# A change to a kernel

A Trainium2 kernel in raw Bass for eight cores. Each change is traced through the code before it is run; then its result is given, and at the end why.

## The reference

~~~python
import jax, jax.numpy as jnp
from jax import lax
import numpy as np
D_MODEL = 1024
BATCH = 4
SEQ = 8192
DEPTH = 2
CHUNK = 64
Q_BLOCK = 128
FOX_HEADS = 8
FOX_HEAD_DIM = 64
FOX_WIDTH = FOX_HEADS * FOX_HEAD_DIM
CONV_WIDTH = 512
CONV_K = 3
EVEN_IN = 3 * FOX_WIDTH + FOX_HEADS + 3 * CONV_WIDTH
EVEN_MIX = FOX_WIDTH + CONV_WIDTH
GMLP_BLOCK = 128
GMLP_GROUPS = 8
GMLP_WIDTH = D_MODEL
GMLP_GROUP_DIM = GMLP_WIDTH // GMLP_GROUPS
FFN_HIDDEN = -(-8 * D_MODEL // (3 * 256)) * 256
ALPHA = (2.0 * DEPTH) ** 0.25
BETA = (8.0 * DEPTH) ** -0.25
N_EVEN = (DEPTH + 1) // 2
N_ODD = DEPTH // 2
LN_EPS = 1e-5
kernel_name = "fox_shortconv_gmlp_deepnorm_trunk"
def layer_norm(x, g, b):
    xf = x.astype(jnp.float32)
    mu = jnp.mean(xf, axis=-1, keepdims=True)
    var = jnp.mean(jnp.square(xf - mu), axis=-1, keepdims=True)
    return ((xf - mu) * lax.rsqrt(var + LN_EPS) * g + b).astype(x.dtype)
def forgetting_attention(q, k, v, log_f):
    bsz, s_len, h, dh = q.shape
    nb = s_len // Q_BLOCK
    c = jnp.cumsum(log_f, axis=1).transpose(0, 2, 1)
    kh = k.transpose(0, 2, 1, 3)
    vh = v.transpose(0, 2, 1, 3)
    qb = q.reshape(bsz, nb, Q_BLOCK, h, dh).transpose(1, 0, 3, 2, 4)
    cb = c.reshape(bsz, h, nb, Q_BLOCK).transpose(2, 0, 1, 3)
    pos = jnp.arange(s_len)
    posb = pos.reshape(nb, Q_BLOCK)
    scale = dh ** -0.5
    def block(args):
        q_blk, c_blk, p_blk = args
        s = jnp.einsum('bhqd,bhkd->bhqk', q_blk, kh,
                       preferred_element_type=jnp.float32) * scale
        s = s + c_blk[..., :, None] - c[..., None, :]
        s = jnp.where(p_blk[:, None] >= pos[None, :], s, -jnp.inf)
        p = jax.nn.softmax(s, axis=-1)
        return jnp.einsum('bhqk,bhkd->bhqd', p.astype(vh.dtype), vh)
    o = lax.map(block, (qb, cb, posb))
    return o.transpose(1, 0, 3, 2, 4).reshape(bsz, s_len, h * dh)
def short_conv_mixer(h, b_gate, c_gate, conv_w):
    s_len = h.shape[1]
    z = c_gate * h
    zp = jnp.pad(z, ((0, 0), (CONV_K - 1, 0), (0, 0)))
    y = conv_w[0] * zp[:, 0:s_len]
    for i in range(1, CONV_K):
        y = y + conv_w[i] * zp[:, i:i + s_len]
    return b_gate * y
def fox_conv_mixer(x, w_in, b_f, conv_w, w_out):
    bsz, s_len, _ = x.shape
    proj = x @ w_in
    cuts = np.cumsum([FOX_WIDTH, FOX_WIDTH, FOX_WIDTH, FOX_HEADS, CONV_WIDTH, CONV_WIDTH]).tolist()
    q, k, v, f_logit, b_gate, c_gate, h = jnp.split(proj, cuts, axis=-1)
    log_f = jax.nn.log_sigmoid((f_logit + b_f).astype(jnp.float32))
    heads = (bsz, s_len, FOX_HEADS, FOX_HEAD_DIM)
    attn = forgetting_attention(q.reshape(heads), k.reshape(heads), v.reshape(heads), log_f)
    conv = short_conv_mixer(h, b_gate, c_gate, conv_w)
    return jnp.concatenate([attn.astype(x.dtype), conv], axis=-1) @ w_out
def gmlp_mixer(x, w_in, v_ln_g, v_ln_b, w_s, b_s, w_out):
    bsz, s_len, _ = x.shape
    uv = jax.nn.gelu(x @ w_in, approximate=False)
    u, v = jnp.split(uv, 2, axis=-1)
    v = layer_norm(v, v_ln_g, v_ln_b)
    nc = s_len // GMLP_BLOCK
    vb = v.reshape(bsz, nc, GMLP_BLOCK, GMLP_GROUPS, GMLP_GROUP_DIM)
    chunk_id = jnp.arange(GMLP_BLOCK) // CHUNK
    mask = chunk_id[None, :] <= chunk_id[:, None]
    w = jnp.where(mask[None], w_s, jnp.zeros((), w_s.dtype))
    s = jnp.einsum('gij,bcjgd->bcigd', w, vb) + b_s.T[None, None, :, :, None]
    return (u * s.reshape(bsz, s_len, GMLP_WIDTH)) @ w_out
def swiglu(x, w_in, w_out):
    gate, up = jnp.split(x @ w_in, 2, axis=-1)
    return (jax.nn.silu(gate) * up) @ w_out
def setup_inputs(seed: int = 0) -> dict:
    key = jax.random.key(seed)
    ks = jax.random.split(key, 20)
    nrm = jax.random.normal
    f32 = jnp.float32
    return {
        "x": nrm(ks[0], (BATCH, SEQ, D_MODEL), f32),
        "even_w_in": nrm(ks[1], (N_EVEN, D_MODEL, EVEN_IN), f32) * D_MODEL ** -0.5,
        "even_b_f": jax.random.uniform(ks[2], (N_EVEN, FOX_HEADS), f32, 1.0, 5.0),
        "even_conv_w": nrm(ks[3], (N_EVEN, CONV_K, CONV_WIDTH), f32) * CONV_K ** -0.5,
        "even_w_out": nrm(ks[4], (N_EVEN, EVEN_MIX, D_MODEL), f32) * (EVEN_MIX ** -0.5 * BETA),
        "odd_w_in": nrm(ks[5], (N_ODD, D_MODEL, 2 * GMLP_WIDTH), f32) * D_MODEL ** -0.5,
        "odd_v_ln_g": 1.0 + 0.1 * nrm(ks[6], (N_ODD, GMLP_WIDTH), f32),
        "odd_v_ln_b": 0.1 * nrm(ks[7], (N_ODD, GMLP_WIDTH), f32),
        "odd_w_s": nrm(ks[8], (N_ODD, GMLP_GROUPS, GMLP_BLOCK, GMLP_BLOCK), f32) * GMLP_BLOCK ** -0.5,
        "odd_b_s": 1.0 + 0.1 * nrm(ks[9], (N_ODD, GMLP_GROUPS, GMLP_BLOCK), f32),
        "odd_w_out": nrm(ks[10], (N_ODD, GMLP_WIDTH, D_MODEL), f32) * (GMLP_WIDTH ** -0.5 * BETA),
        "mix_ln_g": 1.0 + 0.1 * nrm(ks[11], (DEPTH, D_MODEL), f32),
        "mix_ln_b": 0.1 * nrm(ks[12], (DEPTH, D_MODEL), f32),
        "ffn_w_in": nrm(ks[13], (DEPTH, D_MODEL, 2 * FFN_HIDDEN), f32) * D_MODEL ** -0.5,
        "ffn_w_out": nrm(ks[14], (DEPTH, FFN_HIDDEN, D_MODEL), f32) * (FFN_HIDDEN ** -0.5 * BETA),
        "ffn_ln_g": 1.0 + 0.1 * nrm(ks[15], (DEPTH, D_MODEL), f32),
        "ffn_ln_b": 0.1 * nrm(ks[16], (DEPTH, D_MODEL), f32),
    }
def reference(x, even_w_in, even_b_f, even_conv_w, even_w_out, odd_w_in, odd_v_ln_g,
              odd_v_ln_b, odd_w_s, odd_b_s, odd_w_out, mix_ln_g, mix_ln_b, ffn_w_in,
              ffn_w_out, ffn_ln_g, ffn_ln_b):
    for layer in range(DEPTH):
        i = layer // 2
        if layer % 2 == 0:
            m = fox_conv_mixer(x, even_w_in[i], even_b_f[i], even_conv_w[i], even_w_out[i])
        else:
            m = gmlp_mixer(x, odd_w_in[i], odd_v_ln_g[i], odd_v_ln_b[i], odd_w_s[i],
                           odd_b_s[i], odd_w_out[i])
        x = layer_norm(ALPHA * x + m, mix_ln_g[layer], mix_ln_b[layer])
        x = layer_norm(ALPHA * x + swiglu(x, ffn_w_in[layer], ffn_w_out[layer]),
                       ffn_ln_g[layer], ffn_ln_b[layer])
    return x
~~~

## The kernel

This version passes the check below. Parts that the changes do not touch are left out, as marked.

~~~python
import numpy as np
from contextlib import ExitStack
import concourse.bass as bass
import concourse.mybir as mybir
from concourse.bass_utils import run_bass_kernel_spmd
F32 = mybir.dt.float32
BF16 = mybir.dt.bfloat16
AF = mybir.ActivationFunctionType
ALU = mybir.AluOpType
D = 1024
KC = 8
SEQ = 8192
# ... lines 13 to 23 left out
class Tile:
    def __init__(self, S, ap, lo, hi, name):
# ... lines 26 to 31 left out
        S.tiles.append(self)
    def k(self, *sub):
        return ('T', self.id) + sub
# ... lines 35 to 38 left out
class Sched:
# ... lines 40 to 46 left out
    def claim(self, key, deps):
        t = self.tiles[key[1]]
        t.keys.add(key)
        for o in self.tiles:
            if o is t or o.hi <= t.lo or o.lo >= t.hi or not o.keys:
                continue
            o.dead = True
            for k in o.keys:
                w = self.last_writer.get(k)
                if w is not None:
# ... lines 57 to 63 left out
    def add(self, eng, fns, reads=(), writes=(), dkey=None):
# ... lines 65 to 69 left out
        op.is_dma = dkey is not None
# ... lines 71 to 86 left out
        for k in writes:
# ... lines 88 to 90 left out
            if w is not None:
# ... lines 92 to 98 left out
        deps.pop(id(op), None)
        op.deps = list(deps.values())
        for r in reads:
            rd = self.readers.setdefault(r, {'eng': {}, 'dma': []})
            if op.is_dma:
                rd['dma'].append(op)
# ... lines 105 to 110 left out
        self.ops[eng].append(op)
        return op
    def emit(self, stack):
# ... lines 114 to 137 left out
        def run_engine(e, eng):
            waited = {}
            for op in self.ops[e]:
# ... lines 141 to 161 left out
                if (not op.is_dma) and op.sig is not None:
# ... lines 163 to 189 left out
def build():
# ... lines 191 to 230 left out
    with st:
        arena = st.enter_context(nc.sbuf_tensor("arena", [128, AW], F32))
        bpairs = [st.enter_context(nc.psum_tensor(f"bpair{i}", [128, 1024], F32)) for i in range(4)]
        banks = [bpairs[i // 2][:, (i % 2) * 512:(i % 2 + 1) * 512] for i in range(8)]
        S = Sched(nc)
        rot = {'n': 0, 'set': list(range(8))}
        def nb():
# ... lines 238 to 255 left out
        lnscr = [dict(st=C.t(12, 'st', 2), mv=C.t(2, 'mv', 2), ve=C.t(1, 've', 2), rs=C.t(1, 'rs', 2), nb=C.t(1, 'nb', 2)) for _ in range(8)]
# ... lines 257 to 267 left out
        A = Area(XT0, XT0 + 4 * 2048)
# ... lines 269 to 274 left out
        A = Area(R0, R0 + 14848)
# ... lines 276 to 282 left out
        A = Area(R0 + 14848, AW)
# ... lines 284 to 301 left out
        A = Area(R0 + 14848, R0 + 29696)
# ... lines 303 to 307 left out
        RB = R0
        W1s = [[Tile(S, arena, RB + 32256 + i * 1024, RB + 32256 + (i + 1) * 1024, 'W1r') for i in range(3)] for _ in range(2)]
        gbv = Tile(S, arena, RB + 34304, RB + 35328, 'gbv')
        def ffn_areas():
            A = Area(RB, RB + 11264)
            W2 = [A.t(512, 'W2') for _ in range(NJ)]
            A = Area(RB + 11264, RB + 16896)
            aTt = [A.t(2816, 'aTt') for _ in range(2)]
            A = Area(RB + 16896, RB + 24064)
# ... lines 317 to 319 left out
            A = Area(RB + 29696, RB + 32256)
# ... lines 321 to 325 left out
        A = Area(RB, RB + 16896)
# ... lines 327 to 330 left out
        vs = [A.t(1024, 'vs') for _ in range(3)]
        wsT = A.t(512, 'wsT')
        xb3 = [A.t(512, 'xb3') for _ in range(2)]
        vln = [Tile(S, arena, RB + 22016 + i * 512, RB + 22016 + (i + 1) * 512, 'vln') for i in range(4)]
# ... lines 335 to 340 left out
        def w_load(tl, src, dk, after=()):
# ... lines 342 to 345 left out
        def xo_load(t, after=()):
# ... lines 347 to 389 left out
        def group(lhs, rhs, reads, rows=128):
            for k0 in range(0, KC, CH):
                yield CH
                if k0 == 0:
                    bk, bkk = nb()
# ... lines 395 to 438 left out
        def q_groups(t):
# ... lines 440 to 443 left out
            for hp in range(4):
                bk, bkk = yield from group(lambda kc: Wq[kc].b[:, hp * 128:(hp + 1) * 128], lambda kc: x3[:, kc, :], xk + [w.k() for w in Wq])
                for o in range(2):
                    S.add('dve', lambda e, bk=bk, o=o, hp=hp: e.tensor_scalar(out=q3[0:64, 2 * hp + o, :], in0=bk[o * 64:(o + 1) * 64, :], scalar1=0.125, scalar2=None, op0=ALU.mult),
# ... lines 448 to 452 left out
        def gates_a(t):
            f, c = f64[t % 2], cs[t % 2]
            S.add('act', lambda e: e.activation(out=f.f[0:64, :], in_=f.f[0:64, :], func=AF.Exp, scale=-1.0), reads=[f.k()], writes=[f.k()])
            S.add('act', lambda e: e.activation(out=f.f[0:64, :], in_=f.f[0:64, :], func=AF.Ln, bias=1.0, scale=1.0), reads=[f.k()], writes=[f.k()])
            S.add('dve', lambda e: e.tensor_tensor_scan(out=c.f[0:64, :], data0=onesf.f[0:64, :], data1=f.f[0:64, :], initial=0.0, op0=ALU.mult, op1=ALU.add),
                  reads=[f.k(), onesf.k()], writes=[c.k()])
        def gates_b(t):
            c, kp, qp = cs[t % 2], kparts[t % 2], qparts[t % 2]
            o3 = ordm.f[0:64, :].rearrange("p (m q) -> p m q", m=2)
            bk, bkk = nb()
# ... lines 463 to 471 left out
            S.add('dve', lambda e: e.tensor_scalar(out=q3[0:64, :, :], in0=k3[0:64, :, :], scalar1=-1.0, scalar2=None, op0=ALU.mult), reads=[kp.k(r) for r in range(3)], writes=[qp.k()])
# ... lines 473 to 480 left out
        def proj(t):
            if t == 0:
                x3 = XO[0].b3(8, 512)
                kb = [nb() for _ in range(4)]
                vb = [nb() for _ in range(4)]
# ... lines 486 to 494 left out
            elif t == 1:
# ... lines 496 to 524 left out
        def drain(n):
            while deferred and n > 0:
                deferred.pop(0)[1]()
                n -= 1
        def drain_tag(tag):
            while any(d[0] == tag for d in deferred):
                deferred.pop(0)[1]()
        def halo():
            for cc in range(4):
                for (off_, nm) in ((512, 'c'), (1024, 'h')):
                    yield 1
                    bx, bxk = nb()
# ... lines 537 to 540 left out
                    else:
                        S.add('dve', lambda e, bx=bx, cc=cc: e.tensor_tensor(out=zhalo.f3(4, 64)[:, cc, :], in0=bx[:, 0:64], in1=chl.f[:, 0:64], op=ALU.mult),
                              reads=[bxk, chl.k()], writes=[zhalo.k(cc)])
        def conv(t, ccs=(0, 1, 2, 3), hooks=None):
            x3, xk = src_of(t, 0)
            wk = [w.k() for w in Wbch]
            cs_ = cst[t % 2]
            for cc in ccs:
# ... lines 549 to 563 left out
                S.add('dve', lambda e, bh=bh, z3=z3, i=i: e.tensor_tensor(out=z3[:, :, 2:130], in0=bh.rearrange("p (b t) -> p b t", b=4),
                                                                          in1=ctm[i].f.rearrange("p (b t) -> p b t", b=4), op=ALU.mult),
# ... lines 566 to 568 left out
                def tap0(cc=cc, i=i, y3=y3, z3=z3, zk=zk):
                    S.add('dve', lambda e: e.tensor_scalar(out=y3, in0=z3[:, :, 0:128], scalar1=cw.f[:, cc * 3:cc * 3 + 1], scalar2=None, op0=ALU.mult), reads=zk, writes=[ytm[i].k()])
                def tap(kk, cc=cc, i=i, y3=y3, z3=z3, zk=zk):
                    S.add('dve', lambda e: e.scalar_tensor_tensor(out=y3, in0=z3[:, :, kk:kk + 128], scalar=cw.f[:, cc * 3 + kk:cc * 3 + kk + 1], in1=y3, op0=ALU.mult, op1=ALU.add),
                          reads=zk + [ytm[i].k()], writes=[ytm[i].k()])
                def gate(cc=cc, i=i):
                    S.add('dve', lambda e: e.tensor_tensor(out=cs_.b3(4, 512)[:, cc, :], in0=btm[i].f, in1=ytm[i].f, op=ALU.mult), reads=[btm[i].k(), ytm[i].k()], writes=[cs_.k(cc)])
                    if cc == 3:
                        S.add('sp', lambda e: e.dma_start(out=mixT_s[512:1024, t * 512:(t + 1) * 512].rearrange("(c p) t -> p c t", p=128), in_=cs_.b3(4, 512)),
                              reads=[cs_.k(c) for c in range(4)], writes=[('mixc', t)], dkey=('cst', t % 2))
                for fn in (tap0, lambda tap=tap: tap(1), lambda tap=tap: tap(2), gate):
                    deferred.append((tag, fn))
            if ccs[-1] == 3 and t + 4 < 8:
                xo_load(t + 4)
        def stats(z, zk, step=0, sc=None):
            if step < 2:
                sc = lnscr[ln_ctr[0] % 8]
                ln_ctr[0] += 1
            stt, mv, ve, rs = sc['st'], sc['mv'], sc['ve'], sc['rs']
            if step < 2:
                S.add('dve', lambda e: e.bn_stats(out=stt.f[:, 0:6], in_=z[:, 0:512]), reads=[zk], writes=[stt.k(0)])
            if step == 1:
                return sc
            S.add('dve', lambda e: e.bn_stats(out=stt.f[:, 6:12], in_=z[:, 512:1024]), reads=[zk], writes=[stt.k(1)])
            S.add('dve', lambda e: e.bn_aggr(out=mv.f[:, 0:2], in_=stt.f[:, 0:12]), reads=[stt.k(0), stt.k(1)], writes=[mv.k()])
            S.add('dve', lambda e: e.tensor_scalar(out=ve.f[:, 0:1], in0=mv.f[:, 1:2], scalar1=EPS, scalar2=None, op0=ALU.add), reads=[mv.k()], writes=[ve.k()])
            S.add('pool', lambda e: e.tensor_tensor(out=rs.f[:, 0:1], in0=ve.f[:, 0:1], in1=mhalf.f[:, 0:1], op=ALU.pow), reads=[ve.k(), mhalf.k()], writes=[rs.k()])
            return sc
        class LNOut:
            def __init__(self, Z, xb, gb, res_s, res_key, out_s, out_key, XTd, lag):
# ... lines 599 to 601 left out
                self.pend = []
                self.stores = []
                self.nl = 0
            def load(self):
                g = self.nl
                if g >= 32:
                    return
                self.nl += 1
                z = self.Z[g % len(self.Z)]
                rk = [] if self.res_key is None else [(self.res_key, g)]
                S.add('sp', lambda e: e.dma_start(out=z.f, in_=self.res_s[g * 128:(g + 1) * 128, :]), reads=rk, writes=[z.k()], dkey=('Zl', z.lo))
            def half(self, g, hf, bk, bkk):
                z = self.Z[g % len(self.Z)]
                S.add('dve', lambda e: e.scalar_tensor_tensor(out=z.f[:, hf * 512:(hf + 1) * 512], in0=z.f[:, hf * 512:(hf + 1) * 512], scalar=ALPHA, in1=bk,
                                                              op0=ALU.mult, op1=ALU.add), reads=[bkk, z.k()], writes=[z.k()])
            def post(self, g):
                for p in self.pieces(g):
                    p()
            def pieces(self, g):
                z = self.Z[g % len(self.Z)]
                sc = {}
                return [lambda: sc.update(stats(z.f, z.k(), 1)), lambda: stats(z.f, z.k(), 2, sc), lambda: self.gain(g, z, sc['mv']), lambda: self.bias(g, z, sc['rs'])]
            def gain(self, g, z, mv):
                S.add('dve', lambda e: e.scalar_tensor_tensor(out=z.f, in0=z.f, scalar=mv.f[:, 0:1], in1=self.gb[0].f, op0=ALU.subtract, op1=ALU.mult),
                      reads=[z.k(), mv.k(), self.gb[0].k()], writes=[z.k()])
            def bias(self, g, z, rs):
                S.add('dve', lambda e: e.scalar_tensor_tensor(out=z.f, in0=z.f, scalar=rs.f[:, 0:1], in1=self.gb[1].f, op0=ALU.mult, op1=ALU.add),
                      reads=[z.k(), rs.k(), self.gb[1].k()], writes=[z.k()])
                self.stores.append(g)
                if self.XTd is not None:
                    xb = self.xb[g % len(self.xb)]
                    S.add('pool', lambda e: e.tensor_copy(out=xb.b, in_=z.f), reads=[z.k()], writes=[xb.k()])
                    self.pend.append(g)
            def store(self):
                if self.stores:
                    g = self.stores.pop(0)
                    z = self.Z[g % len(self.Z)]
                    S.add('sp', lambda e: e.dma_start(out=self.out_s[g * 128:(g + 1) * 128, :], in_=z.f), reads=[z.k()], writes=[(self.out_key, g)], dkey=('Zs', z.lo))
            def transpose(self):
                g = self.pend.pop(0)
                t, b = g // 4, g % 4
                xb = self.xb[g % len(self.xb)]
                dst = self.XTd[t]
                S.add('sp', lambda e: e.dma_start_transpose(dst.b3(8, 512)[:, :, b * 128:(b + 1) * 128], xb.b), reads=[xb.k()], writes=[dst.k(b)], dkey=('xT', xb.lo))
            def tick(self):
                if len(self.pend) > self.lag:
                    self.transpose()
            def flush(self):
                while self.stores:
                    self.store()
                while self.pend:
# ... lines 653 to 665 left out
        def out_start():
# ... lines 667 to 669 left out
            ln1.load()
# ... lines 671 to 673 left out
        def out_block(g):
# ... lines 675 to 677 left out
            ln1.load()
# ... lines 679 to 683 left out
            p = ln1.pieces(g)
            for fn in p[:3] + [lambda: (p[3](), ln1.store())]:
                deferred.append((('ln', g % 3), fn))
# ... lines 687 to 732 left out
        def o_finish(qt, h):
# ... lines 734 to 744 left out
            def fin():
                S.add('dve', lambda e: e.tensor_tensor(out=os_[lo:lo + 64, h // 2, :], in0=o.f[lo:lo + 64, :], in1=rc.f[lo:lo + 64, :], op=ALU.mult),
# ... lines 747 to 750 left out
            for i in range(4):
                deferred.append((tag, lambda i=i: rec(i)))
            deferred.append((tag, fin))
        def pv(k):
# ... lines 755 to 762 left out
            for ab in range(2):
                j = ab * 4 + i
                fns.append(mm(bo[:, c0:512], vseg[sl].b3(8, 128)[:, j, :], pT[k % 3].b3(2, 512)[:, ab, c0:512], first and ab == 0, last and ab == 1))
# ... lines 766 to 768 left out
        def logits(idx):
# ... lines 770 to 781 left out
            for ab in range(2):
                fns.append(mm(bp[:, ab * 512 + c0:(ab + 1) * 512], kseg[sl].b[0:70, (ab * 4 + i) * 128:(ab * 4 + i + 1) * 128],
                              q3[0:70, h, c0:512], True, not diag))
                if diag:
                    fns.append(mm(bp[:, ab * 512 + c0:ab * 512 + c0 + 128], identb.b, maskb.b[:, ab * 128:(ab + 1) * 128], False, True))
# ... lines 787 to 797 left out
        for ph in range(7):
# ... lines 799 to 802 left out
            for _ in range(phase_steps[ph]):
# ... lines 804 to 811 left out
                else:
                    ending = at_edge(k, False)
                    while not done and (grp['open'] if ending else bal > 0):
                        r = next(fil, None)
                        if r is None:
# ... lines 817 to 831 left out
        def ffn_in(L, X, F, tail, hook):
            ctr = [0, 0]
            held = [None]
            def unit(j, t):
# ... lines 836 to 839 left out
                bg, bgk = nb()
                bu, buk = nb()
# ... lines 842 to 852 left out
                S.add('dve', lambda e: e.tensor_tensor(out=at.b[:, hf * 512:(hf + 1) * 512], in0=bu, in1=sgt.b, op=ALU.mult),
# ... lines 854 to 857 left out
                elif hf == 1:
# ... lines 859 to 864 left out
                        for jj in ([2] if j == 1 else [3, 4] if j == 2 else [j + 2]):
                            if jj < NJ:
                                w1_load(L, jj)
                    hook(j)
                if (j, t) in tail:
                    tail[(j, t)]()
                unit(j, t)
        def w2_loads(L, F):
            return [lambda k=k: S.add('pool', lambda e: e.dma_start(out=F['W2'][k].b, in_=ffn_w2[L, k * 128:(k + 1) * 128, :]),
                                      writes=[F['W2'][k].k()], dkey=('w2', k % 4)) for k in range(NJ)]
        JS = 18
        def a_load(F, tt_, part):
            sl = tt_ % 2
            lo, hi = (0, JS) if part == 0 else (JS, NJ)
            a3 = F['aTt'][sl].b3(NJ, 256)
            S.add('sp', lambda e: e.dma_start(out=a3[:, lo:hi, :], in_=aT_s[lo * 128:hi * 128, tt_ * 256:(tt_ + 1) * 256].rearrange("(k p) t -> p k t", p=128)),
                  reads=[('aT', j, tt_ // 2) for j in range(lo, hi)], writes=[F['aTt'][sl].k(part)], dkey=('aTt', sl, part))
        def ffn_out(F, ln, hook):
            for tt_ in range(16):
                if tt_ + 1 < 16 and tt_ >= 1:
                    a_load(F, tt_ + 1, 0)
                    a_load(F, tt_ + 1, 1)
                at = F['aTt'][tt_ % 2]
                a3 = at.b3(NJ, 256)
                def part(bk, bkk, b, hf, p):
                    lo, hi = ((0, JS), (JS, NJ))[p]
                    S.add('pe', [mm(bk, a3[:, c, b * 128:(b + 1) * 128], F['W2'][c].b[:, hf * 512:(hf + 1) * 512], c == 0, c == NJ - 1) for c in range(lo, hi)],
                          reads=[at.k(p)] + [F['W2'][c].k() for c in range(lo, hi)], writes=[bkk])
                held = {}
                if tt_ == 0:
                    for p in range(2):
                        for b in range(2):
                            for hf in range(2):
                                if p == 0:
                                    held[b, hf] = nb()
                                part(*held[b, hf], b, hf, p)
                for b in range(2):
                    g = 2 * tt_ + b
                    hook(g)
                    ln.store()
                    ln.load()
                    for hf in range(2):
                        if tt_ == 0:
                            bk, bkk = held[b, hf]
                        else:
                            bk, bkk = nb()
                            part(bk, bkk, b, hf, 0)
                            part(bk, bkk, b, hf, 1)
                        ln.half(g, hf, bk, bkk)
                    ln.post(g)
                    ln.tick()
        def ffn_hooks(L, F, g_row, b_row, ln, extra):
            todo = w2_loads(L, F)
            def hook(j):
                for _ in range(2):
                    if todo and j >= 1:
                        todo.pop(0)()
                if j == 12:
                    load_gb(F['gb'], g_row, b_row, ('gbf', L))
                if j >= 13 and extra:
                    extra.pop(0)()
                if j == 20:
                    ln.load()
                    ln.load()
                    a_load(F, 0, 0)
                if j == 21:
                    a_load(F, 1, 0)
            return hook
        ln2 = LNOut(F0['Z'], F0['xb'], F0['gb'], x1_s, 'x1', x2_s, 'x2', X2, 1)
        wuv_todo = [lambda k=k: S.add('pool', lambda e: e.dma_start(out=Wuv[k].b, in_=w_in1[k * 128:(k + 1) * 128, :]),
                                      writes=[Wuv[k].k()], dkey=('wuv', k % 4)) for k in range(8)]
        early = wuv_todo[0:5]
        late = wuv_todo[5:]
        def last_out(g):
            run(out_block(g))
            drain(99)
        tail0 = {jt: (lambda i=i: last_out(28 + i)) for i, jt in enumerate([(0, 4), (0, 5), (0, 6), (1, 0)])}
        tail0.update({(1, 3): ln1.transpose, (1, 5): ln1.transpose})
        ffn_in(0, X1, F0, tail0, ffn_hooks(0, F0, ffn_g[0:1, :], ffn_b[0:1, :], ln2, early))
        assert not ln1.pend and not ln1.stores
# ... lines 945 to 951 stand in the diff
                ld(wsTf.k(), wsTf.f, wsT_d, 'c20')
                ld(rows.k('v'), rows.f[0:1, :], vln_b, 'c21')
                ld(rows.k('s'), rows.f[32:33, :], b_s, 'c22')
        ffn_out(F0, ln2, hook_c1)
        ln2.store()
        for k in range(8):
            w_load(Wo1[k], w_out1[k * 128:(k + 1) * 128, :], ('wo', k % 4))
        load_gb(gb1, mix_g[1:2, :], mix_b[1:2, :], 'gb1')
        def spatial_consts():
            S.add('dve', lambda e: e.tensor_copy(out=wsT.b, in_=wsTf.f), reads=[wsTf.k()], writes=[wsT.k()])
            S.add('dve', lambda e: e.memset(wsT.b3(8, 128)[64:128, :, 0:64], 0.0), reads=[wsT.k()], writes=[wsT.k()])
            S.add('dve', lambda e: e.memset(bL.f, 0.0), writes=[bL.k()] + [bL.k(r) for r in range(6)])
            S.add('dve', lambda e: e.memset(bR.f, 0.0), writes=[bR.k()] + [bR.k(r) for r in range(6)])
            hi_, lo_, rh, rl = parts
            S.add('dve', lambda e: e.memset(hi_.b[64:65, :], 1.0), writes=[hi_.k('1')])
            def split(p, src, sk, hi_, lo_, sl, key):
                S.add('dve', lambda e: e.tensor_copy(out=hi_.b[p:p + 1, sl], in_=src), reads=[sk], writes=[hi_.k(key)])
                S.add('dve', lambda e: e.tensor_tensor(out=lo_.b[p:p + 1, sl], in0=src, in1=hi_.b[p:p + 1, sl], op=ALU.subtract), reads=[sk, hi_.k(key)], writes=[lo_.k(key)])
            split(0, rows.f[0:1, :], rows.k('v'), hi_, lo_, slice(0, D), 'v')
            split(32, rows.f[32:33, :], rows.k('s'), hi_, lo_, slice(0, D), 's')
            for hf in range(2):
                bk, bkk = nb()
                S.add('pe', [mm(bk, onesb.b, wsT.b[:, hf * 512:(hf + 1) * 512], True, True)], reads=[onesb.k(), wsT.k()], writes=[bkk])
                split(0, bk[0:1, :], bkk, rh, rl, slice(hf * 512, (hf + 1) * 512), hf)
            for i, (tl, r, src, p, ks) in enumerate(((bL, 4, hi_, 64, '1'), (bL, 5, hi_, 64, '1'), (bL, 0, hi_, 0, 'v'), (bL, 1, hi_, 0, 'v'), (bL, 2, lo_, 0, 'v'), (bL, 3, lo_, 0, 'v'), (bR, 4, hi_, 32, 's'), (bR, 5, lo_, 32, 's'),
                                                     (bR, 0, rh, 0, (0, 1)), (bR, 1, rl, 0, (0, 1)), (bR, 2, rh, 0, (0, 1)), (bR, 3, rl, 0, (0, 1)))):
# ... lines 978 to 989 stand in the diff
                    bk, bkk = nb()
                    S.add('pe', [mm(bk, x3[:, kc, b * 128:(b + 1) * 128], Wuv[kc].b[:, 1024 + hf * 512:1024 + (hf + 1) * 512], kc == 0, kc == 7) for kc in range(KC)],
                          reads=[X2[t].k(b)] + [w.k() for w in Wuv], writes=[bkk])
# ... lines 993 to 1016 stand in the diff
                    bk, bkk = nb()
                    fns = []
                    for q in range(4):
                        g = hf * 4 + q
                        fns.append(mm(bk[:, q * 128:(q + 1) * 128], bL.b[:, g * 128:(g + 1) * 128], bR.b[:, g * 128:(g + 1) * 128], True, False))
                        fns.append(mm(bk[:, q * 128:(q + 1) * 128], vln[b].b[:, g * 128:(g + 1) * 128], wsT.b3(8, 128)[:, g, :], False, True))
                    S.add('pe', fns, reads=[vln[b].k(), wsT.k()] + [x.k(r) for x in (bL, bR) for r in range(6)], writes=[bkk])
                    S.add('dve', lambda e, bk=bk, hf=hf, b=b: e.tensor_tensor(out=g3[:, hf * 4:(hf + 1) * 4, b * 128:(b + 1) * 128],
# ... lines 1025 to 1063 stand in the diff
        a_load(F1, 1, 1)
        ffn_out(F1, ln4, lambda g: None)
        ln4.flush()
        S.emit(st)
    return nc
def make_in_maps(inputs):
    f = lambda a: np.ascontiguousarray(np.asarray(a, dtype=np.float32))
    x = f(inputs["x"])
    shared = {
        "w_in0": f(inputs["even_w_in"][0]),
        "b_f": f(inputs["even_b_f"][0]).reshape(8, 1),
        "cwl": f(np.asarray(inputs["even_conv_w"][0]).reshape(3, 4, 128).transpose(2, 1, 0).reshape(128, 12)),
        "w_out0": f(inputs["even_w_out"][0]),
        "w_in1": f(inputs["odd_w_in"][0]),
        "vln_g": f(inputs["odd_v_ln_g"][0]).reshape(1, D),
        "vln_b": f(inputs["odd_v_ln_b"][0]).reshape(1, D),
        "wsT": f(np.asarray(inputs["odd_w_s"][0]).transpose(2, 0, 1).reshape(128, 1024)),
        "b_s": f(inputs["odd_b_s"][0]).reshape(1, D),
        "w_out1": f(inputs["odd_w_out"][0]),
        "mix_g": f(inputs["mix_ln_g"]), "mix_b": f(inputs["mix_ln_b"]),
        "ffn_w1": f(np.asarray(inputs["ffn_w_in"]).reshape(2, 8, 128, 2, NJ, 128).transpose(0, 4, 2, 1, 3, 5).reshape(2, NJ, 128, 8, 256)), "ffn_w2": f(inputs["ffn_w_out"]),
        "ffn_g": f(inputs["ffn_ln_g"]), "ffn_b": f(inputs["ffn_ln_b"]),
    }
    shared["eyed"] = np.eye(128, dtype=np.float32)
    pp = np.arange(64)
    head, oth, blk = pp // 8, (pp % 8) // 4, pp % 4
    same = head[:, None] == head[None, :]
    s_idx = np.arange(128)[:, None]
    t_idx = np.arange(128)[None, :]
    tri = np.where(s_idx <= t_idx, 0.0, NEG).astype(np.float32)
    full0 = np.zeros((128, 128), np.float32)
    fulln = np.full((128, 128), NEG, np.float32)
    in_maps = []
    for c in range(8):
        b, par = c // 2, c % 2
        xb = x[b]
        blocks = xb.reshape(64, 128, D)
        own = np.ascontiguousarray(blocks[par::2]).reshape(NOWN, D)
        other = np.ascontiguousarray(blocks[1 - par::2]).reshape(NOWN, D)
        halo = np.zeros((32, 2, D), np.float32)
        for i in range(32):
            g = 2 * i + par
            if g > 0:
                halo[i] = xb[g * 128 - 2:g * 128]
        order = 2 * blk + np.where(oth == 0, par, 1 - par)
        ordm = np.stack([same & (order[:, None] < order[None, :]), same]).astype(np.float32)
        pack = lambda a: np.ascontiguousarray(a.T.reshape(8, 128, 8, 512).transpose(2, 1, 0, 3))
        mask = np.concatenate([tri, fulln if par == 0 else full0], axis=1)
        m = dict(shared)
        m.update({"xTown": pack(own), "xToth": pack(other), "xown": own,
                  "xhaloT": np.ascontiguousarray(halo.reshape(64, D).T), "maskd": np.ascontiguousarray(mask), "ordd": ordm})
        in_maps.append(m)
    return in_maps
_NC = None
def kernel(**inputs):
    global _NC
    if _NC is None:
        _NC = build()
    in_maps = make_in_maps(inputs)
    res = run_bass_kernel_spmd(_NC, in_maps, core_ids=list(range(8)))
    outf = np.empty((4, 64, 128, D), np.float32)
    for c in range(8):
        b, par = c // 2, c % 2
        outf[b, par::2] = np.asarray(res.results[c]["out"]).reshape(32, 128, D)
    return outf.reshape(4, SEQ, D)
~~~

## The check

Each version is built for the chip and then run in the instruction-level simulator with its race detector on. The run must end, and the outputs must be finite and agree with the reference within bounds. A version can fail by a data race, a semaphore race, a deadlock, NaN or inf, wrong values, a read of memory that it has not written, or a refusal by the build. The simulator fills memory that was never written with NaN and refuses most reads of bytes that still belong to an earlier tile.

## Change 1, to the kernel above

~~~diff
--- before.py
+++ after.py
@@ -945,7 +945,7 @@
         a_load(F0, 0, 1)
         a_load(F0, 1, 1)
         def hook_c1(g):
-            if g >= 2 and late:
+            if g >= 6 and late:
                 late.pop(0)()
             if g == 16:
                 ld(gbv.k(), gbv.f, vln_g[0:1, :].broadcast_to([128, D]), 'gbv')
@@ -978,12 +978,35 @@
                 S.add('sp', lambda e, tl=tl, r=r, src=src, p=p: e.dma_start(out=tl.b[r:r + 1, :], in_=src.b[p:p + 1, :]),
                       reads=[src.k(x) for x in ks], writes=[tl.k(r)], dkey=('row', i))
         ln3 = LNOut(F0['Z'], F0['xb'] + xb3, gb1, x2_s, 'x2', x3_s, 'x3', X3, 3)
-        ln3.load()
-        ln3.load()
+        for _ in range(4):
+            ln3.load()
         u3 = uT.f3(8, 512)
         g3 = gst.b3(8, 512)
+        held3 = []
+        def fin_a(g):
+            p = ln3.pieces(g)
+            for fn in p[:3]:
+                fn()
+            held3.append(p[3])
+        def fin_b():
+            held3.pop(0)()
+            ln3.store()
+            ln3.load()
+            if len(ln3.pend) > 1:
+                ln3.transpose()
+        def v_norm_a(b):
+            v = vs[b % 3]
+            return (b, v, stats(v.f, v.k()))
+        def v_norm_b(b, v, sc):
+            mv, rs, nbt = sc['mv'], sc['rs'], sc['nb']
+            S.add('dve', lambda e: e.tensor_scalar(out=nbt.f[:, 0:1], in0=mv.f[:, 0:1], scalar1=-1.0, scalar2=rs.f[:, 0:1], op0=ALU.mult, op1=ALU.mult),
+                  reads=[mv.k(), rs.k()], writes=[nbt.k()])
+            S.add('act', lambda e: e.activation(out=v.f, in_=v.f, func=AF.Identity, bias=nbt.f[:, 0:1], scale=rs.f[:, 0:1]),
+                  reads=[v.k(), rs.k(), nbt.k()], writes=[v.k()])
+            S.add('pool', lambda e: e.tensor_tensor(out=vln[b].b, in0=v.f, in1=gbv.f, op=ALU.mult), reads=[v.k(), gbv.k()], writes=[vln[b].k()])
         def g_v(t):
             x3 = X2[t].b3(8, 512)
+            g0 = 4 * (t - 2)
             for b in range(4):
                 v = vs[b % 3]
                 for hf in range(2):
@@ -993,24 +1016,29 @@
                     S.add('act', lambda e, bk=bk, hf=hf, v=v: e.activation(out=v.f[:, hf * 512:(hf + 1) * 512], in_=bk, func=AF.Gelu), reads=[bkk], writes=[v.k()])
                 if ln2.pend and b == 2:
                     ln2.transpose()
-                sc = stats(v.f, v.k())
-                mv, rs, nbt = sc['mv'], sc['rs'], sc['nb']
-                S.add('dve', lambda e, mv=mv, rs=rs, nbt=nbt: e.tensor_scalar(out=nbt.f[:, 0:1], in0=mv.f[:, 0:1], scalar1=-1.0, scalar2=rs.f[:, 0:1], op0=ALU.mult, op1=ALU.mult),
-                      reads=[mv.k(), rs.k()], writes=[nbt.k()])
-                S.add('act', lambda e, v=v, rs=rs, nbt=nbt: e.activation(out=v.f, in_=v.f, func=AF.Identity, bias=nbt.f[:, 0:1], scale=rs.f[:, 0:1]),
-                      reads=[v.k(), rs.k(), nbt.k()], writes=[v.k()])
-                S.add('pool', lambda e, v=v, b=b: e.tensor_tensor(out=vln[b].b, in0=v.f, in1=gbv.f, op=ALU.mult), reads=[v.k(), gbv.k()], writes=[vln[b].k()])
-        def g_u(t):
+                if b == 0 and t >= 2:
+                    fin_a(g0 + 2)
+                if b >= 1:
+                    vn = v_norm_a(b - 1)
+                    if t >= 2:
+                        if b == 2:
+                            fin_a(g0 + 3)
+                        else:
+                            fin_b()
+                    v_norm_b(*vn)
+            return v_norm_a(3)
+        def g_u(t, cs_):
             x3 = X2[t].b3(8, 512)
-            for c in range(8):
+            for c in cs_:
                 bk, bkk = nb()
                 S.add('pe', [mm(bk, Wuv[kc].b[:, c * 128:(c + 1) * 128], x3[:, kc, :], kc == 0, kc == 7) for kc in range(KC)],
                       reads=[X2[t].k(b) for b in range(4)] + [w.k() for w in Wuv], writes=[bkk])
                 S.add('act', lambda e, bk=bk, c=c: e.activation(out=u3[:, c, :], in_=bk, func=AF.Gelu), reads=[bkk], writes=[uT.k(c)])
-                if c % 2 == 1 and ln3.pend:
-                    ln3.transpose()
-                if t == 0 and c == 3:
-                    spatial_consts()
+                if t >= 1:
+                    if c in (1, 4):
+                        fin_a(4 * (t - 1) + c // 3)
+                    if c in (2, 5):
+                        fin_b()
         def g_spatial(t):
             for b in range(4):
                 for hf in range(2):
@@ -1025,39 +1053,46 @@
                                                                               in0=bk.rearrange("p (q t) -> p q t", q=4),
                                                                               in1=u3[:, hf * 4:(hf + 1) * 4, b * 128:(b + 1) * 128], op=ALU.mult),
                           reads=[bkk] + [uT.k(hf * 4 + q) for q in range(4)], writes=[gst.k(b, hf)])
-        def g_out(t):
+        def g_out(t, vn):
             for b in range(4):
                 g = 4 * t + b
-                ln3.store()
-                ln3.load()
+                if t == 7 and b < 3:
+                    if b:
+                        fin_b()
+                    if b < 2:
+                        fin_a(26 + b)
                 for hf in range(2):
                     bk, bkk = nb()
                     S.add('pe', [mm(bk, g3[:, c, b * 128:(b + 1) * 128], Wo1[c].b[:, hf * 512:(hf + 1) * 512], c == 0, c == 7) for c in range(KC)],
                           reads=[gst.k(b, 0), gst.k(b, 1)] + [w.k() for w in Wo1], writes=[bkk])
                     ln3.half(g, hf, bk, bkk)
-                if b > 0:
-                    ln3.post(g - 1)
-                if b == 3:
-                    ln3.post(g)
-        for t in range(9):
-            if t < 8:
-                g_v(t)
+                if b == 0 and vn is not None:
+                    v_norm_b(*vn)
+        g_u(0, range(4))
+        v_norm_b(*g_v(0))
+        spatial_consts()
+        g_u(0, range(4, 8))
+        g_spatial(0)
+        for t in range(1, 8):
+            vn = g_v(t)
             if t == 7:
                 w1_load(1, 0)
                 w1_load(1, 1)
-            if t >= 1:
-                g_out(t - 1)
-            if t < 8:
-                g_u(t)
-                g_spatial(t)
+            g_out(t - 1, vn)
+            g_u(t, range(8))
+            g_spatial(t)
+        g_out(7, None)
+        rest3 = []
+        for i in range(28, 32):
+            rest3 += [lambda i=i: fin_a(i), fin_b]
         ln4 = LNOut(F1['Z'], F1['xb'], F1['gb'], x3_s, 'x3', out, 'out', None, 1)
         def tail_step():
-            if ln3.stores:
-                ln3.store()
-            if ln3.pend:
+            if rest3:
+                rest3.pop(0)()
+            elif ln3.pend:
                 ln3.transpose()
-        tail1 = {(0, t): tail_step for t in range(2, 7)}
-        tail1.update({(1, t): tail_step for t in range(1, 4)})
+        tail1 = {(0, t): tail_step for t in range(0, 7)}
+        tail1.update({(1, t): tail_step for t in range(0, 5)})
         ffn_in(1, X3, F1, tail1, ffn_hooks(1, F1, ffn_g[1:2, :], ffn_b[1:2, :], ln4, []))
         assert not ln3.pend and not ln3.stores
         a_load(F1, 0, 1)
~~~

### Trace

1. The diff, in order.
 - `hook_c1`: the three `late` loads (`Wuv[5..7]`) move from g = 2, 3, 4 to g = 6, 7, 8.
 - `ln3` preload: four loads instead of two, into `Z[0..3]`.
 - New `fin_a`, `fin_b`, `held3`: LN3 is split into stats and gain, then bias, store, load and transpose.
 - New `v_norm_a` and `v_norm_b`: the norm of `v` is split, touching `lnscr`, `vs`, `vln`, `gbv`.
 - `g_v`: norms run one block late, with LN3 steps for t >= 2. It returns block 3's first half.
 - `g_u(t, cs_)`: takes a column list and runs LN3 steps for t >= 1. `spatial_consts` leaves it.
 - `g_out(t, vn)`: store, load and post leave; the pending norm enters.
 - Main loop reordered, `rest3` added, `tail1` grown to 12 calls.

2. Late weights. Is `Wuv[5..7]` still loaded before its first read? `ffn_out(F0)` calls `hook(g)` for g = 0..31, so the pops fall at g = 6, 7, 8. The first reader is `g_u(0, range(4))`, added after `ffn_out` returns, with all `w.k()` in its reads. It closes.

3. How many Z slots? Their line is left out. The printed bounds run from RB+16896 to RB+24064, and `vln` starts at RB+22016, which leaves 5120 words before `vln`. That fits five slots of 1024. The trace below also works with four.

4. Do the four preloads overwrite an unstored LN2 block? With five slots, LN2's last users are 30 in slot 0, 31 in slot 1, 27 in slot 2, 28 in slot 3. `ln.store()` at g = 31 stores 30, and `ln2.store()` after `ffn_out` stores 31. The preloads come afterwards and write `z.k()`, the key that the stores and pool copies read. It closes for Z itself.

5. Load count against `half`. Loads issued are 4 plus the number of `fin_b` calls.
 - t = 1: `g_out(0, vn)` uses 0..3, loads = 4. `g_u(1)`: c = 1 `fin_a(0)`, c = 2 `fin_b`, c = 4 `fin_a(0 + 4//3 = 1)`, c = 5 `fin_b`. Loads = 6.
 - t = 2: `g_v(2)` has g0 = 0: b = 0 `fin_a(2)`, b = 1 `fin_b`, b = 2 `fin_a(3)`, b = 3 `fin_b`. Loads = 8, and `g_out(1)` uses 4..7.
 - t = 7: `g_v(7)` has g0 = 20 and finishes 22 and 23. Loads = 28, and `g_out(6)` uses 24..27. `g_u(7)` finishes 24 and 25, loads = 30.
 - `g_out(7)`: b = 0 `fin_a(26)`, half 28; b = 1 `fin_b`, load 30, `fin_a(27)`, half 29; b = 2 `fin_b`, load 31, half 30; b = 3 half 31.
 Every half finds its residual. Load n+4 is issued after store n, so it takes slot (n-1) mod 5, already stored, or with four slots slot n, just stored.

6. Does `held3` apply the right bias piece? Each `fin_a` appends one and the next `fin_b` pops it; the pairs never cross. The piece reads `sc['rs']` from its own scratch. At most about two `stats` calls fall between, against `ln_ctr[0] % 8`. It closes.

7. `v` reuse. Block 3 uses `vs[0]`, as block 0 does. `v_norm_b` for block 0 is added at b = 1, before the b = 3 Gelu writes. Block 3's norm is added in `g_out(t-1, vn)` at b = 0, before the next `g_v`. `vln[3]` is then written after `g_spatial(t-1)` and before `g_spatial(t)`. Closures in `v_norm_b` bind call-local names, so late evaluation takes the right tiles. The new forms use the former engines: DVE, ScalarE and a pool multiply, all in SBUF. The Trainium skill's GPSIMD page bars PSUM for pool, and no PSUM operand is given to it here.

8. Is `gbv` overwritten by the early W1 loads? `w1_load(1, 0)` and `w1_load(1, 1)` now precede the last `gbv` read, in `g_out(6, vn)`. `W1s` slots 0 and 1 are RB+32256..RB+34304; `gbv` starts at RB+34304, slot 2. W1 index 2 is loaded at j == 1. Disjoint, if the slot is the index mod 3, as the printed three-entry list suggests.

9. Transposes. `fin_b` keeps `pend` at one, so g is transposed at the finish of g+1, with pool copy g+1 in another `xb`. Each X3 write is later than in the former order (g = 0 moves from `g_u(1)` c = 1 to c = 5), so none comes earlier onto a live X2. LN2's pending transpose at b == 2 of `g_v(0)` precedes every LN3 copy.

10. `spatial_consts`. The set of matmuls and norms before it is the former one: `g_v(0)` and `g_u(0)` c = 0..3. It still precedes `g_spatial(0)`. New before it are only loads 2 and 3. Would its scratch `parts` overlay `Z[2]` or `Z[3]`? The allocation of `parts` is left out; nothing printed shows an overlap. `rows` and `wsTf` are loaded during `ffn_out(F0)`, when all Z slots are cycling, so those are elsewhere.

11. Tail count. `rest3` has 8 entries, and `pend` holds 27 at its start. Calls 1..8 are (0,0)..(0,6), (1,0); the `fin_b` at call 2 transposes 27, before unit (0,6) reads `X3[6]`. Call 8 finishes 31 and transposes 30; call 9 at (1,1) transposes 31. Is X3[7] read by (0,7) first? The loop header is left out, but `tail0` puts its last two transposes at (1,3) and (1,5), so tile 7 is visited later than (1,5). Call 9 is earlier than that. `stores` and `pend` are empty at the assert.

12. Are tiles used in the tail claimed by F1? `gb1` is now read until (1,0). The F1 loads before then are at most two W2 tiles from `hook(1)`, RB..RB+1024; `gb` is loaded at j == 12, Z and `aTt` at j == 20. The gb1 allocation is left out. Even if it were first, `gb1[0]` would be last read at call 7 in (0,6), before that hook, and `gb1[1]` would begin at RB+1024. F1's immediate scratch matches F0's layout, disjoint from F0's Z and xb.

13. Waits and banks. Every new access goes through `S.add` with the keys of its tiles, and all engine lists follow one program order, so the dependencies are acyclic. `nb()` results are consumed before rotation; no bank is held across the new steps. ScalarE and VectorE handoffs keep `bkk` in reads.

14. Weighing. The riskiest new access is the tail's use of `gb1`, Z and `xb` after F1 starts, closed by hook(1)'s small footprint and the call numbering of steps 11 and 12. What remains open is unseen placement, chiefly `parts` against the extra preloads. No printed line gives a failure, so the forecast is a pass.

Verdict before the run: it passes the check (chance of passing: 84 in 100).

### Result

The version passed the check. It also gave the right result on a Trainium2 chip.

## Why change 1 passed

A near version gave wrong values:

~~~text
output 0 (4, 8192, 1024): relative error 6.393e-02 (under 2e-2 is asked for); farthest at (3, 8062, 239): -0.9601356983184814 for 0.8873819708824158
~~~

From that version to this one:

~~~diff
--- before.py
+++ after.py
@@ -1057,4 +1057,9 @@
             for b in range(4):
                 g = 4 * t + b
+                if t == 7 and b < 3:
+                    if b:
+                        fin_b()
+                    if b < 2:
+                        fin_a(26 + b)
                 for hf in range(2):
                     bk, bkk = nb()
@@ -1077,9 +1082,6 @@
             g_u(t, range(8))
             g_spatial(t)
-        rest3 = [lambda: fin_a(26), fin_b, lambda: fin_a(27), fin_b]
-        rest3[0]()
-        rest3[1]()
         g_out(7, None)
-        rest3 = rest3[2:]
+        rest3 = []
         for i in range(28, 32):
             rest3 += [lambda i=i: fin_a(i), fin_b]
~~~

Every `ln3.half(g, ...)` needs block g's residual loaded first. With four preloads and one `ln3.load()` in each `fin_b`, load n+4 is issued only when block n is finished. The tightest place is the end. After `g_u(7, range(8))`, blocks 0..25 are finished and 30 loads issued, 0..29. `g_out(7, None)` then accumulates into 28..31. The added `if t == 7 and b < 3:` block finishes 26 at b = 1 (load 30) and 27 at b = 2 (load 31), both before their halves.

The near version ran only `rest3[0]()` and `rest3[1]()` first, so load 30 was issued but load 31 was not. `half(31)` used whatever its Z slot held. The later `fin_b` for block 27 then loaded block 31's residual over that result, so the norm of block 31 saw the raw residual without the mixer output. This order was legal for the dependency tracker, so no race appeared, only finite wrong values. The message fits: sequence row 8062 lies in global block 62, rows 7936..8063, which is local block 31 of the even-parity core. The message does not show the error to be confined to block 31; beside the relative error it gives only the farthest element. The rule, load before accumulate, comes from the code.

The trace in hindsight. The forecast was right. Step 5 decided it: it counts 30 loads after `g_u(7)`, load 30 at b = 1 and load 31 at b = 2. The near version also had the first 30 loads and load 30 in time; what it lacked was load 31 before `half` 31. Step 3's slot count, step 8's W1 slot, step 10's place of `parts`, step 11's visiting order of tile 7 and step 12's place of `gb1` rested on left-out lines. The pass shows that none of these doubts breaks the checked run, and the chip result was right too; it does not reveal the hidden placements themselves.

To carry over. When residual loads are tied to the finishing of earlier blocks, count loads against accumulations through the last tile: a load issued after its `half` raises no race and silently replaces the sum.
